# A change to a kernel

A Trainium2 kernel in raw Bass. Each change is traced through the code before it is run; then its result is given, and at the end why.

## The inputs

From the reference program:

~~~python
D_MODEL = 1024
BATCH = 1
SEQ = 256
DEPTH = 1
HEAD_DIM = 64
BRANCH_WIDTH = D_MODEL // 2
N_BRANCHES = 4
N_HEADS = BRANCH_WIDTH // HEAD_DIM
SSM_HEADS = N_HEADS
SSM_GROUPS = 2
SSM_STATE = 128
SSM_CONV = 4
SSM_CHUNK = 256
SSM_BC = SSM_GROUPS * SSM_STATE
SSM_CONV_DIM = BRANCH_WIDTH + 2 * SSM_BC
MOBA_BLOCK = 256
MOBA_TOPK = 3
MOBA_Q_CHUNK = 64
FOX_Q_BLOCK = 128
SWA_WINDOW = 128
SWA_KV_HEADS = 2
REL_BUCKETS = 32
REL_MAX_EXACT = REL_BUCKETS // 2
REL_MAX_DISTANCE = 1024
N_BIAS_HEADS = 2 * N_HEADS
D_FF = 256 * math.ceil(8 * D_MODEL / 3 / 256)
NORM_EPS = 1e-6
SPLIT_SIZES = (
    BRANCH_WIDTH,
    SSM_CONV_DIM,
    SSM_HEADS,
    3 * BRANCH_WIDTH,
    3 * BRANCH_WIDTH,
    N_HEADS,
    BRANCH_WIDTH,
    2 * SWA_KV_HEADS * HEAD_DIM,
    N_BRANCHES * D_MODEL,
)
D_IN_PROJ = sum(SPLIT_SIZES)
SPLIT_POINTS = [int(v) for v in np.cumsum(SPLIT_SIZES)[:-1]]
CHUNK = 64
Q_BLOCK = 128
N_MIX_HEADS = D_MODEL // HEAD_DIM
RWKV_DECAY_LORA = 64
def setup_inputs(seed=0):
    out = dict(first_inputs(seed))
    for name, value in second_inputs(seed + 1).items():
        if name != "x":
            out[name + "_2"] = value
    return out
def setup_inputs(seed=0):
    import zlib
    import numpy as np
    out = dict(_drawn_inputs(seed))
    spreads = {}
    factors = {'conv_b': 3.3,
     'sinks': 2.795,
     'rwkv_w2_2': 6.622,
     'rwkv_a0_2': 4.159,
     'rwkv_k_k_2': 118.866,
     'rwkv_k_a_2': 3.15,
     'rwkv_gn_g_2': 15.496,
     'rwkv_gn_b_2': 39.949,
     'mla_q_norm_g_2': 8.0,
     'mla_kv_norm_g_2': 8.0,
     'mla_q_qk_g_2': 8.0,
     'mla_k_qk_g_2': 8.0,
     'gdn_o_norm_g_2': 13.124,
     'ln_ffn_g_2': 3.564,
     'rwkv_r_k_2': 4.069}
    for name, (base, spread) in spreads.items():
        noise = np.random.default_rng([zlib.crc32(name.encode()), seed]).standard_normal(out[name].shape)
        drawn = base * np.exp(spread * noise) if base else spread * noise
        out[name] = jnp.asarray(drawn.astype(out[name].dtype))
    for name, factor in factors.items():
        out[name] = (out[name] * factor).astype(out[name].dtype)
    return out
~~~

## The kernel

This version passes the check below. Parts that the changes do not touch are left out, as marked.

~~~python
from contextlib import ExitStack
import concourse.bass as bass
from concourse import mybir
F32 = mybir.dt.float32
F32R = mybir.dt.float32r
I32 = mybir.dt.int32
ALU = mybir.AluOpType
ACT = mybir.ActivationFunctionType
AX_X = mybir.AxisListType.X
P = 128
S = 256
TT = S // P
D = 1024
KD = D // P
HD = 64
NH = 8
# ... lines 17 to 23 left out
RH = 6
# ... lines 25 to 62 left out
CONSTS = [("ident", 128), ("causal", 256), ("ssd_mask", 384), ("mla_mask", 256), ("ones", 256)]
TABLES = [("onehot", 384), ("table_mask", 384)]
def columns(table):
    at, out = 0, {}
# ... lines 67 to 74 left out
UNITS = [(b, h) for b in (2, 0, 1, 3) for h in range(NH)]
# ... lines 76 to 104 left out
           6: [("beta", 0), ("beta", 1), ("g_e",), ("g_k",)]}
PLACES = sorted((matrix(c, h), c, h) for c in range(2) for h in range(RH))
def inverse_names(fam):
    out = [(fam, "t0", g) for g in range(3)]
    out += [("av", 0), ("av", 1)] if fam == "rw" else []
    for lv in range(1, LEVELS):
        out += GDN_PRE.get(lv, []) if fam == "rw" else []
        out += [(fam, "p", lv, g) for g in range(3)]
        if lv < LEVELS - 1:
            out += [(fam, "t", lv, g) for g in range(3)]
        out += [(fam, "tt", lv, g) for g in range(3)]
    return out
SOLVE_RW = [("sa", 0), ("st",), ("gv_T", 0), ("gv_T", 1), ("gk_T",), ("r1", 0), ("r1", 1), ("sa", 1), ("y", 0), ("y", 1)]
POST_RW = [("gn_mean", 0), ("gn_mean", 1), ("gn_var", 0), ("gn_var", 1)]
GDN_MATS = [("decay", g) for g in range(3)] + [("gkk", g) for g in range(4)] + [("gqk", g) for g in range(4)]
SOLVE_G = [("du", 0), ("gst",), ("gr1", 0), ("gr1", 1), ("du", 1), ("o", 0), ("o", 1), ("o_ss", 0), ("o_ss", 1)]
FILLS += ring(MATS + inverse_names("rw") + SOLVE_RW + POST_RW
              + GDN_MATS + inverse_names("gd") + SOLVE_G, ALL8)
FILLS += norm_fills(3) + [(("down2", b), 4 + b) for b in range(4)]
FILL_AT = {name: k for k, (name, _) in enumerate(FILLS)}
FILL_USES = []
_seen = [0] * 8
for _name, _b in FILLS:
    FILL_USES.append(_seen[_b])
    _seen[_b] += 1
def build(nc, x, weights, params, params2, consts, tables, rel_bias, norm_final, positions, table_dram, out):
    with ExitStack() as ctx:
        def sb(name, shape, dt=F32):
            return ctx.enter_context(nc.sbuf_tensor(name, shape, dt))
        sems = {}
        def sem(name):
            if name not in sems:
                sems[name] = ctx.enter_context(nc.semaphore(name))
            return sems[name]
        places = {}
        def placed(name, shape):
            places[name] = (nc.sbuf_base + 31) // 32 * 32
            return sb(name, shape)
        def over(name, place, at, shape):
            return nc.alloc_sbuf_tensor_at(name, [P] + shape, F32R, offset=places[place] + 4 * at)
        rings = [sb(f"weights{i}", [P, SLOT]) for i in range(NRING)]
        X = sb("X", [P, TT, D])
        HN = placed("HN", [P, TT, D])
        HT = placed("HT", [P, KD, S])
        PRM = sb("PRM", [P, NP1])
        CST = sb("CST", [P, NC])
        NF = sb("NF", [P, D])
        RELB = sb("RELB", [32, 2 * NH])
# ... lines 153 to 159 stand in the diff
        OVER_HT, OVER_HN = over("OVER_HT", "HT", 0, [KD, S]), over("OVER_HN", "HN", 0, [KD, S])
        FIRST_HIGH, FIRST_LOW = over("FIRST_HIGH", "BIAS", 0, [KD, S]), over("FIRST_LOW", "BIAS", KD * S, [KD, S])
        IN2_HIGH, IN2_LOW = over("IN2_HIGH", "ARENA", 11008, [KD, S]), over("IN2_LOW", "ARENA", 13056, [KD, S])
        W_HIGH = [[over(f"W_HIGH{b}{i}", "ARENA", at, [PIECE]) for i, at in enumerate(ats)]
                  for b, ats in enumerate(((10240, 14336), (0, 2048), (2816, 4864)))]
        W_LOW = [[over(f"W_LOW{b}{i}", "ARENA", at, [PIECE]) for i, at in enumerate(ats)]
                 for b, ats in enumerate(((12288, 24064), (4096, 6144), (6912, 8960)))]
        HID1_HIGH, HID1_LOW = over("HID1_HIGH", "ARENA", 0, [FF1_KT, S]), over("HID1_LOW", "ARENA", 16384, [FF1_KT, S])
        HID2_HIGH, HID2_LOW = over("HID2_HIGH", "ARENA", 8192, [FF2_KT, S]), over("HID2_LOW", "ARENA", 16384, [FF2_KT, S])
        def area(at, *shape):
            n = 1
            for v in shape:
                n *= v
            a = ARENA[:, at:at + n]
            if len(shape) == 2:
                a = a.rearrange("p (a b) -> p a b", a=shape[0])
            return a
        def prm(name, j=0, n=1):
            a = PCOL[name][0] + j
            return PRM[:, a:a + n]
        P2 = BIAS[:, :, :].rearrange("p a b -> p (a b)")
        def prm2(name, j=0, n=1):
            a = P2COL[name][0] + j
            return P2[:, a:a + n]
        def cst(name):
            a, b = CCOL[name]
            return CST[:, a:b]
        TBL = ARENA[:, 8192:8192 + NT]
        def tbl(name):
            a, b = TCOL[name]
            return TBL[:, a:b]
        ident = cst("ident")
        ones = cst("ones")
        GT = area(0, TT, 4 * D)
        SG = area(5632, 2, 512)
        HF1 = area(6656, 2, 512)
        XBC = area(8192, 8, S)
        CQ1, CK1 = area(10240, 4, S), area(11264, 4, S)
        BQ1, BK1 = area(12288, 4, S), area(13312, 4, S)
        DQ1, DK1 = area(14336, 4, S), area(15360, S)
        CV1, BV1, DV1 = area(15616, TT, BW), area(16640, TT, BW), area(17664, TT, P)
        YB = [HN[:, 0, :].rearrange("p (t w) -> p t w", t=TT)] + [area(17920 + 1024 * i, TT, BW) for i in range(3)]
        SILZ = HN[:, 1, :].rearrange("p (t w) -> p t w", t=TT)
        CB = area(20992, 2, 384)
        XDT = area(21760, TT, BW)
        SB_, PB_, PT_ = area(22784, 2, 384), area(23552, 2, 384), area(24320, 2, 384)
        YT_HIGH = [over(f"YT_HIGH{i}", "ARENA", at, [4, S]) for i, at in enumerate((8192, 9216))]
        YT_LOW = [over(f"YT_LOW{i}", "ARENA", at, [4, S]) for i, at in enumerate((16384, 22016))]
# ... lines 208 to 261 left out
        def piece_parts(k):
            kind = PIECES[k][0]
            rows = {"branch": 4, "down1": 2, "down2": 2}.get(kind, KD)
            b = 1 if kind in ("in1", "out2", "ffn2", "down2") else 2 if kind == "in2" else 0
            n = rows * piece_source(k).shape[-1]
            return [t[b][k % 2][:, 0:n].rearrange("p (k n) -> p k n", k=rows) for t in (W_HIGH, W_LOW)]
        def piece_source(k):
            kind, i, j = PIECES[k]
            width = CHUNKS[CHUNK_AT[kind, i]][2]
            rows = {"branch": 4, "down1": width // D, "down2": width // D}.get(kind, KD)
            w = rings[weight_slots(kind, i)[0]][:, 0:width].rearrange("p (k n) -> p k n", k=rows)
            if kind in ("down1", "down2"):
                return w[:, 2 * j:2 * j + 2, :]
            n = 512 if kind == "branch" else 256
            return w[:, :, j * n:min((j + 1) * n, width // rows)]
        def wait_piece_used(eng, k):
            kind, i, j = PIECES[k]
            if (kind, i) in TOKEN_CHUNKS and j == 0:
                eng.wait_ge(sem("first_halves"), TOKEN_CHUNKS.index((kind, i)) + 1)
            elif kind in ("ffn1", "ffn2", "in1", "in2"):
                eng.wait_ge(sem("jobs_written"), JOB_AT[kind, i, j] + 1)
            elif kind == "branch":
                eng.wait_ge(sem("jobs_written"), JOB_AT[kind, i, 2 * j + 1] + 1)
            elif kind in ("out1", "out2"):
                eng.wait_ge(sem("jobs_written"), JOB_AT[kind, i, 1] + 1)
            elif PIECES[k + 1:k + 2] and PIECES[k + 1][0] == kind:
                eng.wait_ge(sem(kind + "_pieces_read"), pieces_before(kind, i, j, (kind,)))
            else:
                eng.wait_ge(sem("fills_written"), FILL_AT[kind, 3] + 1)
        def attention_units(n):
            return sum(1 for b, _ in ALL_UNITS[:n] if b != 0)
        ALL_UNITS = UNITS + [(4, h) for h in range(MH)]
        NU = len(UNITS)
        block = ctx.enter_context(nc.Block())
        @block.sync
        def _(sp):
            for k, (kind, i, width) in enumerate(CHUNKS):
                if k >= NRING:
                    was, n = CHUNKS[k - NRING][0:2]
                    if (was, n, 0) in PIECE_AT:
                        sp.wait_ge(sem("pieces_split"), max(PIECE_AT[p] for p in PIECES if p[:2] == (was, n)) + 1)
                    else:
                        sp.wait_ge(sem("jobs_written"), max(JOB_AT[j] for j in JOBS if j[:2] == (was, n)) + 1)
                if k == 1:
                    sp.wait_ge(sem("consts_in"), 16 * 3)
                src = weights[OFFSET[k]:OFFSET[k + 1]].rearrange("(p n) -> p n", p=P)
                sp.dma_start(rings[k % NRING][:, 0:width], src).then_inc(sem(f"weights_in{k % NRING}"), 16)
            for b in range(4):
                wait_fill_out(sp, ("down2", b))
                tt, dc = divmod(b, 2)
                sp.dma_start(out[0, tt * P:(tt + 1) * P, dc * 512:(dc + 1) * 512],
                             X[:, tt, dc * 512:(dc + 1) * 512]).then_inc(sem("out_stored"), 16)
            sp.wait_ge(sem("out_stored"), 16 * 4)
        SUMSQ, MEANSQ, RMS, RSTD = [STAT[:, 2 * i:2 * i + 2] for i in range(4)]
        NEGM, RSUM, RREC, ESINK = [STAT[:, 8 + 4 * i:12 + 4 * i].rearrange("p (u t) -> p u t", u=2) for i in range(4)]
        DTT = STAT[:, 24:40]
        NSINK = STAT[:, 40:48]
        EGC = STAT[:, 48:51]
# ... lines 320 to 326 stand in the diff
        def _(pe):
            state = {"fill": 0, "job": 0, "operand": None}
            def wait_operand(k):
                if state["operand"] is not None:
                    if k % 2 == 0:
                        wait_fill_out(pe, (*state["operand"], k // 2))
                    if k == KD - 1:
                        state["operand"] = None
            def open_fill(name):
                f = state["fill"]
                assert FILLS[f][0] == name, (FILLS[f], name)
                b = FILLS[f][1]
                if FILL_USES[f]:
                    pe.wait_ge(sem(f"fill_out{b}"), FILL_USES[f])
                return BK[b]
            def close_fill(ins):
                state["fill"] += 1
                ins.then_inc(sem("fills_written"), 1)
            def open_job(job):
                j = state["job"]
                assert JOBS[j] == job, (JOBS[j], job)
                if j >= 4:
                    pe.wait_ge(sem(f"job_out{j % 4}"), j // 4)
                return BK[j % 4]
            def close_job(ins):
                state["job"] += 1
                ins.then_inc(sem("jobs_written"), 1)
            def chunk(kind, i, k, n):
                slot, turn = weight_slots(kind, i)
                pe.wait_ge(sem(f"weights_in{slot}"), 16 * turn)
                return rings[slot][:, 0:k * n].rearrange("p (k n) -> p k n", k=k)
            def product_f(o, w, a, n=P):
                for k in range(KD):
                    wait_operand(k)
                    ins = pe.matmul(o, w[:, k, a:a + n], HT[:, k, :], start=(k == 0), stop=(k == KD - 1))
                return ins
            def product_t(o, w, tt, a, n, ks=range(KD)):
                for k in ks:
                    ins = pe.matmul(o, HT[:, k, tt * P:(tt + 1) * P], w[:, k, a:a + n],
                                    start=(k == 0), stop=(k == KD - 1))
                return ins
            def norm_transposes(n):
                banks = []
                for b in range(4):
                    banks.append(open_fill(("norm", n, b)))
                    state["fill"] += 1
                for tt in range(TT):
                    pe.wait_ge(sem(f"hn{tt}_ready"), n + 1)
                    for b in range(4):
                        for j in range(2):
                            k = 2 * b + j
                            ins = pe.transpose(banks[b][:, j * S + tt * P:j * S + (tt + 1) * P],
                                               HN[:, tt, k * P:(k + 1) * P], ident)
# ... lines 380 to 412 left out
                for j in range(2):
                    w = split_piece(kind, i, j)
                    for tt in range(TT):
                        if j == 0:
                            o = open_job((kind, i, tt))
                            state["job"] += (1 if tt == 0 else 0)
                        if late and j == 0:
                            pe.wait_ge(sem("y2_split"), 1)
                            product3(o[:, 0:S], [[part[:, k, tt * P:(tt + 1) * P] for k in range(5)] for part in (high, low)],
                                     [[part[:, k, :] for k in range(5)] for part in w], last=False)
                    for tt in range(TT):
                        o = job_bank((kind, i, tt))
                        if late and j == 0:
                            for k in range(5, KD):
                                pe.wait_ge(sem("y2_split"), k - 3)
                                ins = product3(o[:, 0:S], [[part[:, k, tt * P:(tt + 1) * P]] for part in (high, low)],
                                               [[part[:, k, :]] for part in w], first=False, last=(k == KD - 1))
                        else:
                            ins = product3(o[:, j * S:(j + 1) * S],
                                           [[part[:, k, tt * P:(tt + 1) * P] for k in range(KD)] for part in (high, low)],
                                           [[part[:, k, :] for k in range(KD)] for part in w])
                        if j:
                            ins.then_inc(sem("jobs_written"), 1)
                        elif tt:
                            ins.then_inc(sem("first_halves"), 1)
                state["job"] += 1
            pe.wait_ge(sem("params_in"), 16 * 2)
            norm_transposes(0)
            pe.wait_ge(sem("consts_in"), 16 * 3)
            o = open_fill(("table",))
            close_fill(pe.matmul(o[0:2 * NH, 0:384], RELB[:, :], tbl("onehot")[0:32, :], start=True, stop=True))
            first = (FIRST_HIGH, FIRST_LOW)
            stream = [[part[:, k, :] for k in range(KD)] for part in first]
            w = split_piece("in1", 0, 0)
            o = open_job(("in1", 0, 0))
            product3(o[:, 0:S], [[part[:, k, 0:P] for k in range(KD)] for part in w], stream)
            for tt in range(TT):
                ins = product3(o[:, S + tt * P:S + (tt + 1) * P],
                               [[part[:, k, tt * P:(tt + 1) * P] for k in range(KD)] for part in first],
                               [[part[:, k, P:2 * P] for k in range(KD)] for part in w])
            close_job(ins)
            w = split_piece("in1", 0, 1)
            o = open_job(("in1", 0, 1))
            close_job(product3(o[:, 0:S], [[part[:, k, :] for k in range(KD)] for part in w], stream))
            for i in (1, 2, 3):
                f_jobs_split("in1", i, *first)
                if i == 2:
# ... lines 460 to 466 stand in the diff
            for tt in range(TT):
                o = open_fill(("xs_T", tt))
                for k in range(4):
                    ins = pe.transpose(o[:, k * P:(k + 1) * P], XBC[:, k, tt * P:(tt + 1) * P], ident)
                close_fill(ins)
            for g in range(2):
                o = open_fill(("cb", g))
                pe.matmul(o[:, 0:S], XBC[:, 4 + g, 0:P], XBC[:, 6 + g, :], start=True, stop=True)
                close_fill(pe.matmul(o[:, S:384], XBC[:, 4 + g, P:S], XBC[:, 6 + g, P:S], start=True, stop=True))
            for i in range(4, 11):
                (t_jobs_split if ("in1", i) in TOKEN_CHUNKS else f_jobs_split)("in1", i, *first)
# ... lines 478 to 493 stand in the diff
                pb, t = HD * (h % 2), h // 2
                if br == 4:
                    q, k = QTm[0:QK, h, :], KTm[0:QK, h, :]
                elif br == 3:
                    pb, t = HD * (h // 4), h % 4
                    q, k = DQ1[pb:pb + HD, t, :], DK1[pb:pb + HD, :]
                else:
                    Q, K = (CQ1, CK1) if br == 2 else (BQ1, BK1)
                    q, k = Q[pb:pb + HD, t, :], K[pb:pb + HD, t, :]
                for (c0, c1, q0) in ((0, P, 0), (P, 384, P)):
# ... lines 504 to 512 stand in the diff
                    return
                pe.wait_ge(sem("probs_ready"), u + 1)
                n = attention_units(u)
                if n:
                    pe.wait_ge(sem("probsT_by_act"), n)
                for j in range(3):
                    ins = pe.transpose(BK[6][:, j * P:(j + 1) * P], PB_[:, u % 2, j * P:(j + 1) * P], ident)
                ins.then_inc(sem("probsT_written"), 1)
            def values(u):
                br, h = ALL_UNITS[u]
                if br == 0:
                    pe.wait_ge(sem("mix_by_pool"), u + 1 - attention_units(u + 1))
                else:
                    pe.wait_ge(sem("probsT_by_act"), attention_units(u + 1))
                if u >= 1:
                    pe.wait_ge(sem("heads_done"), u)
                V, a = {0: (XDT, h * HD), 1: (BV1, h * HD), 2: (CV1, h * HD), 3: (DV1, (h // 4) * HD),
                        4: (VM, h * HD)}[br]
                o = BK[7][:, (u % 2) * P:(u % 2 + 1) * P]
                pt = PT_[:, u % 2, :]
                pe.matmul(o[:, 0:HD], pt[:, 0:P], V[:, 0, a:a + HD], start=True, stop=True)
                pe.matmul(o[:, HD:2 * HD], pt[:, P:2 * P], V[:, 0, a:a + HD], start=True, stop=False)
                pe.matmul(o[:, HD:2 * HD], pt[:, 2 * P:3 * P], V[:, 1, a:a + HD], start=False, stop=True)\
                    .then_inc(sem("heads_written"), 1)
            for i in range(5, 11):
                wait_job_out(pe, ("in1", i, 0))
                wait_job_out(pe, ("in1", i, 1))
            for name in (("xs_T", 0), ("xs_T", 1), ("cb", 0), ("cb", 1)):
                wait_fill_out(pe, name)
            pe.wait_ge(sem("rows_ready"), 1)
            pe.wait_ge(sem("stream_by_pool"), 1)
            for u in range(NU + 1):
                if u < NU:
                    scores(u)
                if u >= 1:
                    probs_T(u - 1)
                if u < NU:
                    g, half = divmod(u, 2)
                    i, tt = divmod(g, 2)
                    w = chunk("gate", i, KD, 512)
                    o = open_job(("gate", i, tt)) if half == 0 else job_bank(("gate", i, tt))
                    ins = product_t(o[:, :], w, tt, 0, 512, range(4 * half, 4 * half + 4))
                    if half:
                        close_job(ins)
                if u >= 1:
                    values(u - 1)
            def branch_T(i):
# ... lines 560 to 562 left out
                for b in range(2):
                    o = open_fill(("y_T", i, b))
                    for j in range(2):
                        for tt in range(TT):
                            k = 2 * b + j
                            ins = pe.transpose(o[:, j * S + tt * P:j * S + (tt + 1) * P],
                                               YB[i][:, tt, k * P:(k + 1) * P], ident)
# ... lines 570 to 606 left out
            for b in range(4):
                o = open_fill(("mix_T", b))
                for j in range(2):
                    for tt in range(TT):
                        k = 2 * b + j
                        ins = pe.transpose(o[:, j * S + tt * P:j * S + (tt + 1) * P],
                                           HN[:, tt, k * P:(k + 1) * P], ident)
# ... lines 614 to 653 left out
            for t in range(2):
                pe.matmul(o[:, 0:S], ones[:, 0:P], SQM[:, t, :], start=(t == 0), stop=(t == 1))
            close_fill(pe.matmul(o[:, S:2 * S], ones[:, 0:P], SQM[:, 2, :], start=True, stop=True))
# ... lines 657 to 692 left out
            for n, src in enumerate((QM, KM)):
                for b in range(2):
                    o = open_fill(("mla_T", 2 * n + b))
                    for j in range(2):
                        for tt in range(TT):
                            ins = pe.transpose(o[0:QK, j * S + tt * P:j * S + (tt + 1) * P],
                                               src[:, tt * MH + 2 * b + j, :], ident)
# ... lines 700 to 723 left out
            for name, src in ((("b_T",), A3), (("k_T",), K3)):
                o = open_fill(name)
                for t in range(3):
                    ins = pe.transpose(o[:, t * P:(t + 1) * P], src[:, t, 0:P], ident)
                close_fill(ins)
            for c in range(2):
                o = open_fill(("v_T", c))
                for t in range(3):
                    ins = pe.transpose(o[:, t * P:(t + 1) * P], V3[:, t, c * P:(c + 1) * P], ident)
                close_fill(ins)
            o = open_fill(("yM_T",))
            for j in range(2):
                for tt in range(TT):
                    ins = pe.transpose(o[:, j * S + tt * P:j * S + (tt + 1) * P],
                                       YM[:, tt, j * P:(j + 1) * P], ident)
# ... lines 739 to 748 left out
            for kind, src in (("by_b", A3), ("by_k", K3)):
                for g in range(6):
                    o = open_fill((kind, g))
                    for n in range(2):
                        m, c, h = PLACES[2 * g + n]
                        pb, t, c0 = HD * (h % 2), h // 2, c * P
                        a, b = src[pb:pb + HD, t, :], both[pb:pb + HD, :, t * S:(t + 1) * S]
                        oo = o[:, n * S:(n + 1) * S].rearrange("p (q w) -> p q w", q=2)
                        pe.matmul(oo[:, :, HD:P], a[:, c0:c0 + P], b[:, :, c0 + HD:c0 + P], start=True, stop=True)
                        ins = pe.matmul(oo[0:HD, :, 0:HD], a[:, c0:c0 + HD], b[:, :, c0:c0 + HD], start=True, stop=True)
# ... lines 759 to 782 left out
            def delta_rule_part(lv):
# ... lines 784 to 787 left out
                elif lv == 6:
                    pe.wait_ge(sem("gdn_rows"), 1)
                    for o, t, last in tile_slots([("beta", 0), ("beta", 1)]):
                        ins = pe.matmul(o, pair_rows(t), SM8[0:RH, 0:S], start=True, stop=True)
                        if last:
                            close_fill(ins)
                    for name, a in ((("g_e",), 512 + P), (("g_k",), 768)):
                        o = open_fill(name)
                        for t in range(3):
                            ins = pe.matmul(o[:, t * P:(t + 1) * P], pair_rows(t), SM8[0:RH, a:a + P],
                                            start=True, stop=True)
                        close_fill(ins)
            def inverse(fam):
                for o, m, c, h, last in pairs(lambda g: (fam, "t0", g)):
# ... lines 802 to 804 left out
                    ins = pe.transpose(o, TTM[:, m, :], ident)
# ... lines 806 to 844 left out
            for c in range(2):
                o = open_fill(("gv_T", c))
                for t in range(3):
                    ins = pe.transpose(o[:, t * P:(t + 1) * P], GV[:, t, c * P:(c + 1) * P], ident)
                close_fill(ins)
            o = open_fill(("gk_T",))
            for t in range(3):
                ins = pe.transpose(o[:, t * P:(t + 1) * P], GKD[:, t, :], ident)
# ... lines 853 to 883 left out
            for o, m, c, h, last in pairs(lambda g: ("decay", g)):
                rows = SM8[0:RH, S + c * P:S + (c + 1) * P]
                pe.matmul(o, row_of(h, P, 1)[0:RH], rows, start=True, stop=False)
                ins = pe.matmul(o, rows, row_of(h, P, -1)[0:RH], start=False, stop=True)
# ... lines 888 to 948 left out
        def _(act):
# ... lines 950 to 1035 left out
            def take_fill(name, dst, n, scale=1.0, rows=P):
                o = fill_arrived(act, name)
                fill_out(act.activation(dst, o[0:rows, 0:n], ACT.Copy, scale=scale), name)
# ... lines 1039 to 1052 left out
            softplus_parts(0, SPT)
            act.activation(EALOG[0:NH, :], prm("a_log")[0:NH, :], ACT.Exp).then_inc(sem("a_ready"), 1)
# ... lines 1055 to 1069 left out
            def exps(u):
# ... lines 1071 to 1084 left out
                for tt, (c0, c1) in enumerate(((0, P), (P, 384))):
                    ins = act.activation(p[:, c0:c1], s[:, c0:c1], ACT.Exp, bias=NEGM[:, u % 2, tt:tt + 1],
# ... lines 1087 to 1217 left out
            for n, dst in enumerate((QTm, KTm)):
                for b in range(2):
                    take_fill(("mla_T", 2 * n + b), flat(dst[0:QK, 2 * b:2 * b + 2, :]), 512, rows=QK)
# ... lines 1221 to 1306 left out
        def _(dve):
            steps = [0]
            def link(ins):
                steps[0] += 1
                ins.then_inc(sem("dve_steps"), 1)
                dve.wait_ge(sem("dve_steps"), steps[0])
            def bc(ap, shape):
                return ap.to_broadcast(shape)
# ... lines 1315 to 1333 left out
            def split_low(k):
# ... lines 1335 to 1338 left out
                dve.tensor_tensor(low, piece_source(k), high.bitcast(F32), ALU.subtract)\
                    .then_inc(sem("pieces_split"), 1)
            def norm_gains(n):
                gain = [prm("norm_mix", 0, 8), prm("norm_ffn", 0, 8), prm("ln_mix", 0, 8), prm("ln_ffn", 0, 8)][n]
                high, low = {0: (FIRST_HIGH, FIRST_LOW), 2: (IN2_HIGH, IN2_LOW)}.get(n, (OVER_HT, OVER_HN))
                fill_arrived(dve, ("norm", n, 3))
                for b in range(4):
                    operand_high_arrived()
                    o = bank_of(("norm", n, b))
                    for j in range(2):
                        k = 2 * b + j
                        ins = dve.scalar_tensor_tensor(out=low[:, k, :], in0=o[:, j * S:(j + 1) * S],
                                                       scalar=gain[:, k:k + 1], in1=high[:, k, :].bitcast(F32),
                                                       op0=ALU.mult, op1=ALU.subtract)
                    fill_out(ins, ("norm", n, b))
            def take(job, dst, scale=1.0):
                o = job_arrived(dve, job)
                job_out(dve.tensor_scalar(dst, o[:, :], scale, None, ALU.mult), job)
            def softplus(k, src, t, dst):
                dve.scalar_tensor_tensor(out=t, in0=src, scalar=-1.0, in1=src, op0=ALU.mult, op1=ALU.min)\
                    .then_inc(sem("sp_minus_abs"), 1)
                dve.wait_ge(sem("sp_exp"), k + 1)
                dve.tensor_scalar(t, t, 1.0, None, ALU.add).then_inc(sem("sp_exp1"), 1)
                dve.wait_ge(sem("sp_ln"), k + 1)
                link(dve.scalar_tensor_tensor(out=dst, in0=src, scalar=0.0, in1=t, op0=ALU.max, op1=ALU.add))
            def conv_taps(n):
                job, half, _ = conv_tile(n)
                w, _ = conv_weights(n)
                if n < 8 and half == 0:
                    split_low(2 * job[1] + job[2] + 2)
                dve.wait_ge(sem("conv_tap"), n + 1)
                o = STG[:, STAGED[job] % 2, half * S:(half + 1) * S]
                for tap in (2, 1, 0):
                    d = 3 - tap
                    a = ACC[:, n % 2, d:S]
                    ins = dve.scalar_tensor_tensor(out=a, in0=o[:, 0:S - d], scalar=w[tap], in1=a,
                                                   op0=ALU.mult, op1=ALU.add)
                    if tap:
                        link(ins)
                ins.then_inc(sem("conv_sum"), 1)
            def conv_out(n):
                dve.wait_ge(sem("conv_tanh"), n + 1)
                dve.scalar_tensor_tensor(out=conv_tile(n)[2], in0=TH[:, n % 2, :], scalar=1.0, in1=ACC[:, n % 2, :],
                                         op0=ALU.add, op1=ALU.mult).then_inc(sem("conv_done"), 1)
            def convs(first, last):
                for n in range(first, last):
                    conv_taps(n)
                    if n > first:
                        conv_out(n - 1)
                conv_out(last - 1)
            dve.wait_ge(sem("params_in"), 16 * 2)
            dve.tensor_scalar(prm("conv_w", 0, 32), prm("conv_w", 0, 32), 0.5, None, ALU.mult)
# ... lines 1391 to 1396 stand in the diff
            dve.wait_ge(sem("consts_in"), 16 * 3)
            o = fill_arrived(dve, ("table",))
            fill_out(dve.tensor_tensor(PT_[0:2 * NH, 0, :], o[0:2 * NH, 0:384], tbl("table_mask")[0:2 * NH, :],
                                       ALU.add), ("table",))
            split_low(1)
            split_low(2)
            o = job_arrived(dve, ("in1", 0, 0))
            dve.tensor_copy(DK1, o[:, 0:S])
            job_out(dve.tensor_copy(DV1[:, :, :], o[:, S:2 * S].rearrange("p (t w) -> p t w", t=TT)), ("in1", 0, 0))
            split_low(3)
            o = job_arrived(dve, ("in1", 0, 1))
            dve.tensor_scalar(SPX[:, 0:S], o[0:NH, 0:S], prm("dt_bias")[0:NH, :], None, ALU.add)
            job_out(dve.tensor_scalar(SPX[:, S:2 * S], o[32:32 + NH, 0:S], prm("forget_bias")[32:32 + NH, :], -1.0,
                                      ALU.add, ALU.mult), ("in1", 0, 1))
            wait_job_out(dve, ("in1", 0, 0))
            wait_job_out(dve, ("in1", 0, 1))
            dve.sem_inc(sem("params_halved"), 1)
            softplus(0, SPX, SPT, SPX)
            dve.wait_ge(sem("a_ready"), 1)
# ... lines 1416 to 1428 stand in the diff
                o = fill_arrived(dve, ("xs_T", tt))
                src = o[:, :].rearrange("p (h w) -> p h w", h=NH)
                dst = [t[:, tt, :].rearrange("p (h w) -> p h w", h=NH) for t in (XDT, YB[0])]
                dve.tensor_tensor(dst[0], src, bc(DTT[:, tt * NH:(tt + 1) * NH].unsqueeze(2), [P, NH, HD]), ALU.mult)
                fill_out(dve.tensor_tensor(dst[1], src, bc(prm("d_skip", 0, NH).unsqueeze(2), [P, NH, HD]), ALU.mult),
                         ("xs_T", tt))
            for i, dst, scale in ((4, flat(CK1[:, 2:4, :]), 1.0), (5, CV1[:, 1, :], 1.0),
                                  (6, flat(DQ1[:, 2:4, :]), 0.125), (7, flat(BQ1[:, 2:4, :]), 0.125),
                                  (8, flat(BK1[:, 2:4, :]), 1.0), (9, BV1[:, 1, :], 1.0)):
                split_low(2 * i + 2)
                split_low(2 * i + 3)
                take(("in1", i, 1), dst, scale)
            for tt in range(TT):
                dve.wait_ge(sem("z_tanh"), tt + 1)
                o = job_bank(("in1", 10, tt))
                job_out(dve.scalar_tensor_tensor(out=SILZ[:, tt, :], in0=SILZ[:, tt, :], scalar=1.0, in1=o[:, :],
                                                 op0=ALU.add, op1=ALU.mult), ("in1", 10, tt))
            def bias_scores(u):
                br, h = ALL_UNITS[u]
                dve.wait_ge(sem("scores_written"), u + 1)
                if u >= 2:
                    dve.wait_ge(sem("probs_ready"), u - 1)
                o, s = BK[4 + u % 2], SB_[:, u % 2, :]
                if br == 0:
                    dve.tensor_tensor(s, o[:, 0:384], cst("ssd_mask"), ALU.add).then_inc(sem("scores_read"), 1)
                    return
                m = {1: BIAS[:, h, :], 2: cst("causal"), 3: BIAS[:, NH + h, :], 4: cst("mla_mask")}[br]
                init = NSINK[:, h:h + 1] if br == 3 else 3e38
                dve.tensor_tensor_reduce(s[:, 0:P], o[:, 0:P], m[:, P:S], -1.0, init, ALU.add, ALU.min,
                                         NEGM[:, u % 2, 0:1])
                dve.tensor_tensor_reduce(s[:, P:384], o[:, P:384], m, -1.0, init, ALU.add, ALU.min,
                                         NEGM[:, u % 2, 1:2]).then_inc(sem("scores_read"), 1)
            def finish_head(u):
                br, h = ALL_UNITS[u]
                dve.wait_ge(sem("heads_written"), u + 1)
                o = BK[7][:, (u % 2) * P:(u % 2 + 1) * P].rearrange("p (t w) -> p t w", t=TT)
                y = (YM if br == 4 else YB[br])[:, :, h * HD:(h + 1) * HD]
                if br == 0:
                    dve.tensor_tensor(y, o, y, ALU.add).then_inc(sem("heads_done"), 1)
                    return
                if br == 3:
                    link(dve.tensor_tensor(RSUM[:, u % 2, :], RSUM[:, u % 2, :], ESINK[:, u % 2, :], ALU.add))
                link(dve.reciprocal(RREC[:, u % 2, :], RSUM[:, u % 2, :]))
                dve.tensor_tensor(y, o, bc(RREC[:, u % 2, :].unsqueeze(2), [P, TT, HD]), ALU.mult)\
                    .then_inc(sem("heads_done"), 1)
            def normalise_ssd(u):
                if u == 17:
                    dve.wait_ge(sem("heads_done"), 16)
# ... lines 1477 to 1498 left out
            def take_y_T(i):
                for b in range(2):
                    o = fill_arrived(dve, ("y_T", i, b))
                    dve.wait_ge(sem("y_high"), 2 * i + b + 1)
                    for j in range(2):
                        k = 2 * b + j
                        ins = dve.scalar_tensor_tensor(out=YT_LOW[i % 2][:, k, :], in0=o[:, j * S:(j + 1) * S],
                                                       scalar=prm("ssm_norm", k) if i == 0 else 1.0,
                                                       in1=YT_HIGH[i % 2][:, k, :].bitcast(F32),
                                                       op0=ALU.mult, op1=ALU.subtract)
# ... lines 1509 to 1530 left out
            for b in range(4):
                operand_high_arrived()
                fill_out(dve.tensor_tensor(flat(OVER_HN[:, 2 * b:2 * b + 2, :]), bank_of(("mix_T", b))[:, :],
                                           flat(OVER_HT[:, 2 * b:2 * b + 2, :]).bitcast(F32), ALU.subtract), ("mix_T", b))
# ... lines 1535 to 1553 left out
            def hidden_low(high, low, tiles, src, n):
                dve.wait_ge(sem("hidden_high"), n + 1)
                dve.tensor_tensor(flat(low[:, tiles, :]), src, flat(high[:, tiles, :]).bitcast(F32), ALU.subtract)\
# ... lines 1557 to 1645 left out
            for t in range(3):
                for c in range(2):
                    ins = dve.tensor_tensor_scan(G3[:, t, c * P:(c + 1) * P], ones[:, 0:P],
# ... lines 1649 to 1651 left out
            link(dve.tensor_tensor(flat(GM).rearrange("p (m w) -> p m w", m=6), g4,
                                   bc(g4[:, :, HD - 1:HD], [P, 6, P]), ALU.subtract))
            dve.tensor_tensor(E3[:, :, :], GM[:, :, :], LW[:, :, :], ALU.subtract).then_inc(sem("decay_sums"), 1)
# ... lines 1655 to 1676 left out
            for n, (m, gain) in enumerate(((QM, "q_qk"), (KM, "k_qk"))):
# ... lines 1678 to 1681 left out
                for tt in range(TT):
# ... lines 1683 to 1691 left out
                    dve.tensor_tensor(a, r[0], r[1], ALU.subtract)
# ... lines 1693 to 1768 left out
            def delta_rule_part(lv):
# ... lines 1770 to 1782 left out
                elif lv == 4:
# ... lines 1784 to 1788 left out
                    for c in range(2):
                        ins = dve.tensor_tensor_scan(GCUM[:, c * P:(c + 1) * P], ones[0:RH, 0:P],
# ... lines 1791 to 1806 left out
            def start_inverse(groups=range(3)):
                for g in groups:
                    tt, at = TTM[:, 4 * g:4 * g + 4, :], AT[:, 4 * g:4 * g + 4, :]
                    link(dve.tensor_tensor(tt, at, bc(level_mask(0).unsqueeze(1), [P, 4, P]), ALU.mult))
                    dve.scalar_tensor_tensor(out=tt, in0=tt, scalar=-1.0, in1=bc(ident.unsqueeze(1), [P, 4, P]),
# ... lines 1812 to 1827 left out
            def inverse(fam):
                for lv in range(1, LEVELS):
# ... lines 1830 to 1838 left out
                    for part, t in (("t", TM), ("tt", TTM)):
                        if part == "t" and lv == LEVELS - 1:
                            continue
                        for g in range(3):
                            o = fill_arrived(dve, (fam, part, lv, g))
                            m = flat(t[:, 4 * g:4 * g + 4, :])
                            fill_out(dve.tensor_tensor(m, m, o[:, :], ALU.subtract), (fam, part, lv, g))
# ... lines 1846 to 1861 left out
            def subtract_state(name, rhs):
                for par in range(2):
# ... lines 1864 to 1866 left out
                    fill_out(dve.tensor_tensor(r, r, src, ALU.subtract), (name, par))
# ... lines 1868 to 1900 left out
            dve.tensor_tensor(OVER_HT[:, 0:5, :], YT2[:, 0:5, :], OVER_HN[:, 0:5, :].bitcast(F32), ALU.subtract)\
# ... lines 1902 to 1907 left out
            def last_low(t):
                dve.wait_ge(sem("y2_high"), 2 + t)
                dve.tensor_tensor(OVER_HT[:, 5 + t, :], YT2[:, 5 + t, :], OVER_HN[:, 5 + t, :].bitcast(F32), ALU.subtract)\
# ... lines 1911 to 1938 left out
        def _(pool):
            wait_fill_out(pool, ("table",))
            pool.dma_start(table_dram, PT_[0:2 * NH, 0, :].unsqueeze(1).to_broadcast([2 * NH, P, 384])).then_inc(sem("table_stored"), 16)
# ... lines 1942 to 1948 left out
            diagonal = bass.AP(tensor=table_dram.tensor, offset=table_dram.offset + P - 1,
                               ap=[[383, P], [P * 384, 2 * NH], [1, S]])
# ... lines 1951 to 1973 left out
            for tt in range(TT):
                pool.tensor_copy(KM[:, tt * MH:(tt + 1) * MH, NOPE:QK],
                                 KR[:, tt, :].unsqueeze(1).to_broadcast([P, MH, ROPE]))\
# ... lines 1977 to 1987 left out
def kernel(**inputs):
# ... lines 1989 to 2027 left out
    def rows(v, at=0):
# ... lines 2029 to 2031 left out
    p1 = {"norm_mix": cols(a["norm_mix"][0]), "norm_ffn": cols(a["norm_ffn"][0]), "ln_mix": cols(a["ln_mix_g_2"][0]),
          "ln_ffn": cols(a["ln_ffn_g_2"][0]), "conv_w": cols(a["conv_w"][0]), "conv_b": cols(a["conv_b"][0]),
          "ssm_norm": cols(a["ssm_norm_w"][0]), "dt_bias": rows(a["dt_bias"][0]), "a_log": rows(a["a_log"][0]),
          "forget_bias": rows(a["forget_bias"][0], 32), "sinks": spread(a["sinks"][0]), "d_skip": spread(a["d_skip"][0])}
# ... lines 2036 to 2047 left out
    p2 = {"mu": cols(mu), "w0": cols(a["rwkv_w0_2"][0]), "a0": cols(a["rwkv_a0_2"][0]), "k_k": cols(a["rwkv_k_k_2"][0]),
          "k_a": cols(a["rwkv_k_a_2"][0]), "r_k": cols(a["rwkv_r_k_2"][0].reshape(-1)), "gn_g": cols(a["rwkv_gn_g_2"][0]),
          "gn_b": cols(a["rwkv_gn_b_2"][0]), "q_norm": cols(a["mla_q_norm_g_2"][0]), "kv_norm": cols(a["mla_kv_norm_g_2"][0]),
          "g_conv": cols(a["gdn_conv_w_2"][0]), "g_alog": rows(a["gdn_a_log_2"][0]), "g_dtb": rows(a["gdn_dt_bias_2"][0]),
# ... lines 2052 to 2066 left out
    table_mask[0:NH] = np.where(dist >= 0, 0.0, NEG)
    table_mask[NH:2 * NH] = np.where((dist >= 0) & (dist < P), 0.0, NEG)
    after = np.where(key >= t, 0.0, NEG)
    c = {"ident": np.eye(P), "causal": np.where(P + t >= key, 0.0, NEG),
         "ssd_mask": np.concatenate([after, after[:, 0:P]], axis=1),
         "mla_mask": np.where(key // 64 <= (P + t) // 64, 0.0, NEG), "ones": np.ones((P, S)), "onehot": onehot,
# ... lines 2073 to 2084 left out
    args.append(nc.dram_tensor("bias_rows_dram", (2 * NH, P, 384), F32, kind="Internal").ap())
# ... lines 2086 to 2089 left out
~~~

## The check

Each version is built for the chip and then run in the instruction-level simulator with its race detector on. The run must end, and the outputs must be finite and agree with the reference within bounds. A version can fail by a data race, a semaphore race, a deadlock, NaN or inf, wrong values, a read of memory that it has not written, or a refusal by the build. The simulator fills memory that was never written with NaN and refuses most reads of bytes that still belong to an earlier tile.

## Change 1, to the kernel above

~~~diff
--- before.py
+++ after.py
@@ -153,7 +153,10 @@
         POS = sb("POS", [P, TT], I32)
         BIAS = placed("BIAS", [P, 2 * NH, S])
         STAT = sb("STAT", [P, 64])
-        SM8 = sb("SM8", [NH, 1792])
+        SM8 = placed("SM8", [P, 1792])
+        DECAY_PARTS = over("DECAY_PARTS", "SM8", 1280, [512])
+        PICK = [placed(f"PICK{i}", [P, NH]) for i in range(2)]
+        PICK = [over(f"PICK_PARTS{i}", f"PICK{i}", 0, [NH]) for i in range(2)]
         negident = sb("negident", [P, P])
         one_minus_mu = sb("one_minus_mu", [P, 11])
         ARENA = placed("ARENA", [P, 26112])
@@ -320,7 +323,7 @@
         EALOG = STAT[:, 51:52]
         QKSS = area(22500, 16)
         POSF = area(22516, 2)
-        SPX, DECAY, ACUM, FCUM, SPT = [SM8[:, a:b] for a, b in ((0, 512), (512, 768), (768, 1024), (1024, 1280), (1280, 1792))]
+        SPX, DECAY, ACUM, FCUM, SPT = [SM8[0:NH, a:b] for a, b in ((0, 512), (512, 768), (768, 1024), (1024, 1280), (1280, 1792))]
         BETA, GCUM, EGCUM, EKEND, GAX, GSPT, GLOG = [SM8[0:RH, a:b] for a, b in (
             (0, 256), (256, 512), (512, 768), (768, 896), (1024, 1280), (1280, 1536), (1536, 1792))]
         @block.tensor
@@ -460,7 +463,7 @@
                     pe.wait_ge(sem("dt_ready"), 1)
                     o = open_fill(("dt_T",))
                     for tt in range(TT):
-                        ins = pe.matmul(o[:, tt * NH:(tt + 1) * NH], SM8[:, tt * P:(tt + 1) * P],
+                        ins = pe.matmul(o[:, tt * NH:(tt + 1) * NH], SM8[0:NH, tt * P:(tt + 1) * P],
                                         ident[0:NH, 0:NH], start=True, stop=True)
                     close_fill(ins)
             pe.wait_ge(sem("conv_done"), 8)
@@ -478,16 +481,18 @@
             def row_of(h, n, sign):
                 a = ident if sign > 0 else negident[:, :]
                 return a[0:NH, h:h + 1].to_broadcast([NH, n])
+            def both_parts(h, n, sign):
+                return PICK[0 if sign > 0 else 1][0:40, h:h + 1].to_broadcast([40, n])
             def scores(u):
                 br, h = ALL_UNITS[u]
                 if u >= 2:
                     pe.wait_ge(sem("scores_read"), u - 1)
                 o = BK[4 + u % 2]
                 if br == 0:
-                    a = SM8[:, 768:768 + S]
+                    a = DECAY_PARTS[0:40, 0:S]
                     for (c0, c1, s0) in ((0, S, 0), (S, 384, P)):
-                        pe.matmul(o[:, c0:c1], row_of(h, P, 1), a[:, s0:S], start=True, stop=False)
-                        ins = pe.matmul(o[:, c0:c1], a[:, s0:s0 + P], row_of(h, c1 - c0, -1),
+                        pe.matmul(o[:, c0:c1], both_parts(h, P, 1), a[:, s0:S], start=True, stop=False)
+                        ins = pe.matmul(o[:, c0:c1], a[:, s0:s0 + P], both_parts(h, c1 - c0, -1),
                                         start=False, stop=True)
                     ins.then_inc(sem("scores_written"), 1)
                     return
@@ -504,9 +509,9 @@
                     n = c1 - c0
                     ins = pe.matmul(o[:, c0:c1], q[:, q0:q0 + P], k[:, 0:n], start=True, stop=(br != 2))
                     if br == 2:
-                        cum = SM8[:, 1024:1280]
-                        pe.matmul(o[:, c0:c1], cum[:, q0:q0 + P], row_of(h, n, 1), start=False, stop=False)
-                        ins = pe.matmul(o[:, c0:c1], row_of(h, P, -1), cum[:, 0:n], start=False, stop=True)
+                        cum = DECAY_PARTS[0:40, S:2 * S]
+                        pe.matmul(o[:, c0:c1], cum[:, q0:q0 + P], both_parts(h, n, 1), start=False, stop=False)
+                        ins = pe.matmul(o[:, c0:c1], both_parts(h, P, -1), cum[:, 0:n], start=False, stop=True)
                 ins.then_inc(sem("scores_written"), 1)
             def probs_T(u):
                 if ALL_UNITS[u][0] == 0:
@@ -1391,6 +1396,8 @@
             dve.tensor_scalar(prm("conv_b", 0, 8), prm("conv_b", 0, 8), 0.5, None, ALU.mult)
             dve.tensor_scalar(NSINK, prm("sinks", 0, 8), -1.0, None, ALU.mult)
             link(dve.tensor_scalar(negident[:, :], ident, -1.0, None, ALU.mult))
+            dve.tensor_tensor(PICK[0][0:40, :], ident[0:40, 0:NH], ident[0:40, 32:32 + NH], ALU.add)
+            dve.tensor_tensor(PICK[1][0:40, :], negident[0:40, 0:NH], negident[0:40, 32:32 + NH], ALU.add)
             norm_scale(0)
             split_low(0)
             norm_gains(0)
@@ -1416,13 +1423,17 @@
             dve.tensor_scalar(DECAY, SPX[:, 0:S], EALOG[0:NH, :], -1.0, ALU.mult, ALU.mult).then_inc(sem("dt_ready"), 1)
             dve.wait_ge(sem("dt_ready"), 1)
             dve.tensor_tensor_scan(ACUM, ones[0:NH, :], DECAY, 0.0, ALU.mult, ALU.add)
-            dve.tensor_tensor_scan(FCUM, ones[0:NH, :], SPX[:, S:2 * S], 0.0, ALU.mult, ALU.subtract)\
-                .then_inc(sem("rows_ready"), 1)
+            link(dve.tensor_tensor_scan(FCUM, ones[0:NH, :], SPX[:, S:2 * S], 0.0, ALU.mult, ALU.subtract))
             convs(0, 8)
             o = fill_arrived(dve, ("dt_T",))
             fill_out(dve.tensor_copy(DTT, o[:, 0:TT * NH]), ("dt_T",))
             split_low(8)
             split_low(9)
+            rows = SM8[0:NH, 768:1280]
+            link(dve.tensor_scalar(DECAY_PARTS[0:40, :], ones[0:40, 0:1].to_broadcast([40, 512]), 0.0, None, ALU.mult))
+            link(dve.tensor_copy(DECAY_PARTS[0:NH, :], rows))
+            dve.tensor_tensor(DECAY_PARTS[32:32 + NH, :], rows, DECAY_PARTS[0:NH, :].bitcast(F32), ALU.subtract)\
+                .then_inc(sem("rows_ready"), 1)
             take(("in1", 3, 1), flat(CQ1[:, 2:4, :]), 0.125)
             wait_fill_out(dve, ("dt_T",))
             for tt in range(TT):
~~~

### Trace

1. The hunks, in order.
   - Allocation: SM8 goes from `[NH, 1792]` to a placed `[P, 1792]`. DECAY_PARTS is an F32R view of SM8 columns 1280..1791. Two placed PICK tensors of `[P, 8]` each get an F32R view, and the name PICK is rebound to the views.
   - SPX, DECAY, ACUM, FCUM and SPT are sliced `SM8[0:NH, ...]`.
   - The `dt_T` matmul reads `SM8[0:NH, ...]`.
   - PE: `both_parts` is added. `scores` uses 40-row operands for br 0 and br 2, in banks 4 and 5.
   - DVE start: two adds write PICK.
   - DVE later: the FCUM scan is linked instead of incrementing `rows_ready`. After `split_low(9)` come a zero fill, a copy and a subtract, and the subtract increments `rows_ready`.

2. Allocation. SM8 is 1792 * 4 = 7168 bytes per partition before and after, because partition count does not alter the bytes per partition. Each PICK adds 32 bytes, so growth is 64 bytes and alignment of the following tensors is kept at 32. `over("DECAY_PARTS", "SM8", 1280, [512])` starts 5120 bytes into SM8 and ends at 5120 + 2048 = 7168, exactly its end. `over("PICK_PARTS0", "PICK0", 0, [NH])` covers 32 bytes, the whole tensor. The comprehension evaluates the `over` calls after both `placed` calls, so `places["PICK0"]` and `places["PICK1"]` exist. No access runs out of bounds.

3. Sliced names. SPX is 8 rows by 512, as before, and the `dt_T` stationary operand is still `[8, 128]` against `ident[0:NH, 0:NH]`. BETA, GCUM and the rest were already `SM8[0:RH, ...]`. In the `decay` pairs, `row_of` is still defined and still used with fp32 rows. These readings are unchanged.

4. PICK contents. `ident[0:40, 0:NH] + ident[0:40, 32:32 + NH]`: row 0 gives 1 in column 0; row 7 gives 1 in column 7; row 20 gives 0 + 0; row 32 gives 1 in column 0; row 39 gives 1 in column 7. All 40 rows are written. PICK[1] uses negident, whose writer is inside `link(...)`, so the wait on `dve_steps` separates that write from this read. Is ident present by then? The immediately preceding printed line reads all of ident to form negident, after `params_in` at 32. PE likewise transposes with ident after that same count, before its `consts_in` wait. The loading lines are left out, but PICK requires nothing that the negident write did not already require. Both inputs of each add start at partition 0, so the two-quadrant hang described on the Trainium skill's VectorE page is not formed.

5. Does PE see PICK complete? The adds carry no increment. PE first reads PICK in `scores(0)`, after `pe.wait_ge(sem("rows_ready"), 1)`. That increment is attached to a much later DVE subtract. The Trainium skill (PSUM page) calls the VectorE queue strict FIFO, and says an increment attached to an engine instruction fires on its completion. The VectorE page adds that the next operation does not start until the pipe empties, while warning that this alone is no read-after-write fence. Between PICK and the subtract stand many linked instructions with waits, such as the FCUM link, so PICK is long finished. Closed.

6. The scan change. ACUM is written, then FCUM inside `link`. The later `rows = SM8[0:NH, 768:1280]` covers ACUM (768..1023) and FCUM (1024..1279). Is ACUM's write visible to the copy? It is followed by FCUM, whose completion is awaited, then by all of `convs(0, 8)`. Each conv has its own waits, so the data is settled before the copy. Closed by the FCUM `link`.

7. The zero fill writes rows 0..39 of columns 1280..1791, which overlaps SPT on rows 0..7. Who still uses SPT? `softplus(0, SPX, SPT, SPX)` lets ACT take Exp and Ln, waits `sp_exp` at 1 and `sp_ln` at 1, and ends in a linked DVE read of `t`. Both ACT uses and the DVE read precede the fill. The `dt_T` matmul reads columns 0..255 only. Its input, `ones[0:40, 0:1]` broadcast to 512, comes from CST, available since `consts_in` at 48. The result is finite zeros on rows 8..31, so no NaN from unwritten rows enters the 40-row contraction.

8. Copy and subtract. The copy writes rows 0..7 after the fill's link. The subtract reads `rows` and `DECAY_PARTS[0:NH]`, both starting at partition 0, after the copy's link, and writes rows 32..39. Is it legal to write at partition 32 from partition 0? The operand rule on the SBUF page fixes dim 0 stepping per operand, and the VectorE page judges input and output quadrants separately. The printed `SPX[:, S:2 * S]` write also takes inputs from partition 32 into partition 0. The start 32 is a quadrant start. The two SBUF inputs share quadrant 0. Rows 32..39 have zero underneath, and the fill was awaited. The address step between the F32 source and F32R destination is one 4-byte element. Closed.

9. Values. Column 0..255 of DECAY_PARTS is ACUM high and low; 256..511 is FCUM. For br 0, `a = DECAY_PARTS[0:40, 0:S]`; with h = 3, `both_parts(3, 128, 1)` selects rows 3 and 35, so the sum is high + low = ACUM[3]. The second matmul gives minus the same row along the partitions. Shapes: first trip stationary `[40, 128]`, moving `[40, 256]`, output columns 0..255; second trip moving `[40, 128]`, output 256..383. For br 2, `cum = DECAY_PARTS[0:40, S:2 * S]`, q0 = 0 then 128, widths 128 and 256, with signs and operand order unchanged. Selection by ±1 is exact and the remainder is kept in the low part, so the rounding of F32R is largely recovered. Does the value written by the copy get rounded? If it were kept whole, the low part would be zero. The destination dtype is F32R, as with the low parts that DVE writes by `tensor_tensor`, so rounding at the write is the ordinary reading.

10. Operand legality on PE. Both operands of each changed matmul are F32R, so types are not mixed inside an instruction. In br 2 the group begins with fp32 q·k with `start=True`, and the F32R matmuls follow with `start=False`. PSUM accumulates fp32 per written element, so the input type does not alter the group. Outputs stay within one bank (384 of 512 columns). Both operands start at partition 0. The Trainium skill does not say anything against a zero step in an F32R operand.

11. Could moving `rows_ready` later hang? The printed waiter is PE, immediately before the unit loop, after it has issued in1 jobs 4..10. DVE reaches the subtract after `convs(0, 8)`, `dt_T`, `split_low(8)` and `split_low(9)`. PE issues `dt_T` after job 2 and its `dt_ready` wait without needing `rows_ready`. The three new DVE instructions wait only for their own steps. ACT and Pool lines are largely left out; no printed one waits on `rows_ready`. The semaphore still receives one increment for a threshold of 1, so no competing increment arises.

12. Later reuse. GSPT and GLOG take columns 1280..1791 in the delta-rule phase. PE's last read of DECAY_PARTS is in unit 15 (br order 2, 0, 1, 3). DVE waits `heads_written` through all units before that phase, and PE completes matmuls in program order. Closed by `dve.wait_ge(sem("heads_written"), u + 1)`.

13. Weighing. No certain fault appears. The riskiest new access is PE's 40-row read of DECAY_PARTS over SPT's old bytes, closed by `rows_ready` on the last of three linked writes. Residual doubt lies in an unseen `rows_ready` waiter and the builder's treatment of broadcast F32R operands. The forecast is that the version passes.

Verdict before the run: it passes the check (chance of passing: 84 in 100).

### Result

The version failed with a data race.

~~~text
PsumBankConflict: PSUM bank conflict (core 0): PE WRITE(bank5) and the earlier PE WRITE(bank5) both use PSUM bank 5, partitions 0-31, and nothing orders them: the earlier instruction is PE instruction #1098 and engine PE is only synchronized with PE instructions through #1087. PSUM collision: two Tensor Engine matmuls from different row tiles (stationary operands at SBUF partitions 64 and 0, tiling mode 64x128) write the same PSUM bank quadrant (partitions 0-127 and 0-127) without ordering. The PE array runs different row tiles of one tiling mode concurrently; on trn2 this is NRT error 1004 (PSUM_COLLISION) at 4 or more fp32 columns per matmul and silently wrong sums at 1-2 columns.
Prior Instruction I-1397 :  PE Matmult out=[dt.float32@bank5_set:[[512, 128], [1, 128]]] in=[dt.float32@ARENA_set+1682432:[[26112, 64], [1, 128]], dt.float32@ARENA_set+1681408:[[26112, 64], [1, 128]]] start_tensor_calc=True stop_tensor_calc=False tile_size=(64, 128) tile_position=(64, 0) 
Current Instruction I-1398 :  PE Matmult out=[dt.float32@bank5_set:[[512, 128], [1, 128]]] in=[dt.float32r@PICK_PARTS0_50_set+1:[[8, 40], [0, 128]], dt.float32r@DECAY_PARTS_49_set+256:[[512, 40], [1, 128]]] start_tensor_calc=False stop_tensor_calc=False tile_size=(64, 128) tile_position=(0, 0) 
~~~

## Trying a fix

The message concerns unit 1: br 2, h = 1, bank 5, first trip. The prior instruction I-1397 is q·k. Its ARENA offsets are 64 * 26112 + 11264 and + 10240, so CK1 and CQ1 at `pb` 64, tile position (64, 0). The current I-1398 reads column 1 of PICK_PARTS0 against DECAY_PARTS + 256. Its 40 rows from partition 0 give size (64, 128) at (0, 0). Both are thus different row tiles of one tiling mode, writing one bank, which queue order does not separate. Formerly these selections had 8 rows and so did not need a 64-row tile. The `[0:40]` operands set it off, for every odd br 2 head and both trips. A repair must leave the 64-row mode. Contracting over all P rows does so, with zeros above row 39; packing the low rows below 32 would give up their quadrant start.

~~~diff
--- before.py
+++ after.py
@@ -483,5 +483,5 @@
                 return a[0:NH, h:h + 1].to_broadcast([NH, n])
             def both_parts(h, n, sign):
-                return PICK[0 if sign > 0 else 1][0:40, h:h + 1].to_broadcast([40, n])
+                return PICK[0 if sign > 0 else 1][:, h:h + 1].to_broadcast([P, n])
             def scores(u):
                 br, h = ALL_UNITS[u]
@@ -490,5 +490,5 @@
                 o = BK[4 + u % 2]
                 if br == 0:
-                    a = DECAY_PARTS[0:40, 0:S]
+                    a = DECAY_PARTS[:, 0:S]
                     for (c0, c1, s0) in ((0, S, 0), (S, 384, P)):
                         pe.matmul(o[:, c0:c1], both_parts(h, P, 1), a[:, s0:S], start=True, stop=False)
@@ -510,5 +510,5 @@
                     ins = pe.matmul(o[:, c0:c1], q[:, q0:q0 + P], k[:, 0:n], start=True, stop=(br != 2))
                     if br == 2:
-                        cum = DECAY_PARTS[0:40, S:2 * S]
+                        cum = DECAY_PARTS[:, S:2 * S]
                         pe.matmul(o[:, c0:c1], cum[:, q0:q0 + P], both_parts(h, n, 1), start=False, stop=False)
                         ins = pe.matmul(o[:, c0:c1], both_parts(h, P, -1), cum[:, 0:n], start=False, stop=True)
@@ -1397,6 +1397,6 @@
             dve.tensor_scalar(NSINK, prm("sinks", 0, 8), -1.0, None, ALU.mult)
             link(dve.tensor_scalar(negident[:, :], ident, -1.0, None, ALU.mult))
-            dve.tensor_tensor(PICK[0][0:40, :], ident[0:40, 0:NH], ident[0:40, 32:32 + NH], ALU.add)
-            dve.tensor_tensor(PICK[1][0:40, :], negident[0:40, 0:NH], negident[0:40, 32:32 + NH], ALU.add)
+            dve.tensor_tensor(PICK[0][:, :], ident[:, 0:NH], ident[:, 32:32 + NH], ALU.add)
+            dve.tensor_tensor(PICK[1][:, :], negident[:, 0:NH], negident[:, 32:32 + NH], ALU.add)
             norm_scale(0)
             split_low(0)
@@ -1431,5 +1431,5 @@
             split_low(9)
             rows = SM8[0:NH, 768:1280]
-            link(dve.tensor_scalar(DECAY_PARTS[0:40, :], ones[0:40, 0:1].to_broadcast([40, 512]), 0.0, None, ALU.mult))
+            link(dve.tensor_scalar(DECAY_PARTS[:, :], ones[:, 0:1].to_broadcast([P, 512]), 0.0, None, ALU.mult))
             link(dve.tensor_copy(DECAY_PARTS[0:NH, :], rows))
             dve.tensor_tensor(DECAY_PARTS[32:32 + NH, :], rows, DECAY_PARTS[0:NH, :].bitcast(F32), ALU.subtract)\
~~~

A 128-row selection occupies the whole array height, so it is no longer another row tile of q·k's 64-row mode, in either trip. SM8 and both PICK tensors already have P partitions, so space does not grow. The fill and the adds write all 128 rows, and rows 40 to 127 contribute exact zeros. Counts and waits stay as they were. What remains is a later fault not reached before, such as the reuse of columns 1280..1791 by GSPT and GLOG; this looks ordered. Chance of passing: 88 in 100.

The patched version passed the check.

The run confirms that the reported conflict is gone in simulation, and no second fault showed; the patched version was not run on a chip. The patch cures the fault: the selections leave the 64-row mode, with no wait added and the split into two parts kept. The sentence "A repair must leave the 64-row mode" is too strong: a semaphore wait between the matmuls of different row tiles would also order their writes. No hunk was tested alone. The forecast's "this looks ordered", on GSPT and GLOG, rests partly on left-out lines. No other printed place needs mending.

## Why change 1 failed

Queue order on PE does not keep apart two matmuls in different row tiles of one tiling mode, so they must not write one bank quadrant unordered. The message states this, and the Trainium skill's PSUM page supports it. Before the change the selections had 8 rows, likely a 32-row tile and so another mode than q·k's.

A run on the chip would be affected too: the PSUM page reports error 1004 for such writes at 4 or more fp32 columns, and here there are 128 (not run).

The trace in hindsight. Step 10 went wrong. It says "Both operands start at partition 0", which holds for the new matmuls, but it did not set them beside the q·k matmul that opens the group. It checked types, `start` flags and bank width, and did not ask whether queue order on PE was enough for one accumulation group. Step 12 leaned on "PE completes matmuls in program order", which serves the reuse it discusses but does not settle two row tiles writing one bank. Step 13's "No certain fault appears" was false. It called the 40-row read of DECAY_PARTS the riskiest new access, while the fault lay in the PSUM write of the matmul that makes that read.

The printed code showed the pair: `q, k = Q[pb:pb + HD, t, :], K[pb:pb + HD, t, :]`, followed in the same `o[:, c0:c1]` by operands `[0:40, ...]`. Going from 8 rows to 40 passes 32. Tracing an odd head of branch 2 by hand, instead of only the h = 3 of branch 0 in step 9, would have exposed the two row tiles.

To carry over. When a change alters the contraction rows of a matmul that shares a PSUM bank with other matmuls, compare tile size and start partition with its neighbours for every head parity: different row tiles of one tiling mode must not write the same bank quadrant unordered.
